# A change to a kernel

A Trainium2 kernel in Tile. Each change is traced through the code before it is run; then its result is given, and at the end why.

## The inputs

From the reference program:

~~~python
D_MODEL = 2048
BATCH = 1
SEQ = 256
DEPTH = 2
CTX_LEN = 256
GRID_W = 64
D_MIX = D_MODEL
HEAD_DIM = 128
ATTN_W = D_MIX // 2
N_HEADS = ATTN_W // HEAD_DIM
N_KV_HEADS = 2
GQA_GROUP = N_HEADS // N_KV_HEADS
KV_W = N_KV_HEADS * HEAD_DIM
POOL_W = D_MIX // 4
POOL_WINDOWS = (2, 4, 8, 16)
POOL_GROUPS = len(POOL_WINDOWS)
POOL_GC = POOL_W // POOL_GROUPS
FOURIER_W = D_MIX - ATTN_W - POOL_W
FOURIER_GROUPS = 4
FOURIER_GC = FOURIER_W // FOURIER_GROUPS
OFF_Q = 0
OFF_K = OFF_Q + ATTN_W
OFF_V = OFF_K + KV_W
OFF_POOL = OFF_V + KV_W
OFF_FOURIER = OFF_POOL + POOL_W
OFF_GATE = OFF_FOURIER + FOURIER_W
IN_W = OFF_GATE + D_MIX
Q_BLOCK = 128
ROPE_THETA = 10000.0
AXIS_ROT = HEAD_DIM // 2
EPS = 1e-6
kernel_name = "hybrid_gqa_pool_fourier_prefix_dit"
_drawn_inputs = setup_inputs
def setup_inputs(seed: int = 0) -> dict:
    key = jax.random.key(seed)
    ks = jax.random.split(key, 20)
    f32 = jnp.float32
    nrm = lambda k, shape: jax.random.normal(k, shape, f32)
    return {
        "x": nrm(ks[0], (BATCH, SEQ, D_MODEL)),
        "c": nrm(ks[1], (BATCH, D_MODEL)),
        "ctx": nrm(ks[2], (BATCH, CTX_LEN, D_MODEL)),
        "c_ctx": nrm(ks[3], (D_MODEL,)),
        "ada_w": nrm(ks[4], (DEPTH, D_MODEL, 3 * D_MODEL)) * (0.5 * D_MODEL ** -0.5),
        "ada_b": nrm(ks[5], (DEPTH, 3 * D_MODEL)) * 0.01,
        "norm_g": 1.0 + 0.02 * nrm(ks[6], (DEPTH, D_MODEL)),
        "w_in": nrm(ks[7], (DEPTH, D_MODEL, IN_W)) * (D_MODEL ** -0.5),
        "q_norm_g": 1.0 + 0.02 * nrm(ks[8], (DEPTH, HEAD_DIM)),
        "k_norm_g": 1.0 + 0.02 * nrm(ks[9], (DEPTH, HEAD_DIM)),
        "pool_w": nrm(ks[10], (DEPTH, POOL_GROUPS, POOL_GC, POOL_GC)) * (POOL_GC ** -0.5),
        "pool_scale": 1.0 + 0.02 * nrm(ks[11], (DEPTH, POOL_W)),
        "fourier_w": nrm(ks[12], (DEPTH, FOURIER_GROUPS, FOURIER_GC, FOURIER_GC)) * (FOURIER_GC ** -0.5),
        "w_out": nrm(ks[13], (DEPTH, D_MIX, D_MODEL)) * (D_MIX ** -0.5),
        "final_norm_g": 1.0 + 0.02 * nrm(ks[14], (D_MODEL,)),
    }
def setup_inputs(seed=0):
    import zlib
    import numpy as np
    out = dict(_drawn_inputs(seed))
    spreads = {}
    factors = {'ctx': 5.366,
     'ada_b': 8.0,
     'norm_g': 8.0,
     'q_norm_g': 8.0,
     'k_norm_g': 8.0,
     'pool_scale': 8.0,
     'final_norm_g': 2.787}
    for name, (base, spread) in spreads.items():
        noise = np.random.default_rng([zlib.crc32(name.encode()), seed]).standard_normal(out[name].shape)
        drawn = base * np.exp(spread * noise) if base else spread * noise
        out[name] = __import__('jax').numpy.asarray(drawn.astype(out[name].dtype))
    for name, factor in factors.items():
        out[name] = (out[name] * factor).astype(out[name].dtype)
    return out
~~~

## The kernel

This version passes the check below. Parts that the changes do not touch are left out, as marked.

~~~python
import math
from contextlib import ExitStack
import numpy as np
import concourse.bacc as bacc
import concourse.bass as bass
import concourse.tile as tile
from concourse import mybir
from concourse._compat import with_exitstack
from concourse.bass_utils import run_bass_kernel_spmd
F32 = mybir.dt.float32
F32R = mybir.dt.float32r
I32 = mybir.dt.int32
BF16 = mybir.dt.bfloat16
AF = mybir.ActivationFunctionType
ALU = mybir.AluOpType
AX = mybir.AxisListType
P = 128
D = 2048
KT = D // P
N = 256
C = 256
T = N + C
NH = 8
EPS = 1e-6
WINDOWS = (2, 4, 8, 16)
AHEAD = 400
ST = 4
KS = 8
ND = (0, 0, 0, 0, 0, 1, 1, 1, 1, 1)
KG = 4
NE = 3
DLOW = -60
LAG_K = 13.0
PFK, QK, Q0 = 2, 1, 1
RATE = 14
LOOK = 42
LATE = 40
WIDE = 3
TJ = 2
T2 = 11
LEAD = 3
LAG_S, LAG_T, LAG_E, LAG_Q = 4.3, 1.4, 5.6, 0.0
GROUPS = (1, 1, 2, 2, 2, 2, 2, 2, 1, 1)
LOW = -400
CHAIN = 200
PRE = 6
FILL = ((1.69, 1.5, 0.55, 1.43, 1.0), (0.04, 1.61, 0.01, 0.66, 0))
VB, VG, VF, VS, VC, VW = 0, 96, 128, 144, 152, 184
# ... lines 49 to 72 left out
):
    nc = tc.nc
    V, S, G, PE = nc.vector, nc.scalar, nc.gpsimd, nc.tensor
    const = ctx.enter_context(tc.tile_pool(name="const", bufs=1))
    hp = ctx.enter_context(tc.tile_pool(name="hp", bufs=1))
    ap_ = ctx.enter_context(tc.tile_pool(name="ap", bufs=1))
    wp = ctx.enter_context(tc.tile_pool(name="wp", bufs=3))
    t2p = ctx.enter_context(tc.tile_pool(name="t2p", bufs=T2))
    sp = ctx.enter_context(tc.tile_pool(name="sp", bufs=4))
    mm = ctx.enter_context(tc.tile_pool(name="mm", bufs=4, space=bass.MemoryType.PSUM))
    sm = ctx.enter_context(tc.tile_pool(name="sm", bufs=4, space=bass.MemoryType.PSUM))
    late = {"f4": ctx.enter_context(tc.tile_pool(name="f4p", bufs=4))}
    count = [0]
    def name(s):
        count[0] += 1
        return f"{s}_{count[0]}"
    def t2(s, shape=(P, 512), dt=F32):
        return t2p.tile(list(shape), dt, tag="t2", name=name(s))
    def mmt():
        return mm.tile([P, 512], F32, tag="mm", name=name("mm"))
    def smt():
        return sm.tile([P, 512], F32, tag="sm", name=name("sm"))
    vt = const.tile([P, VW], F32, name="vt")
    nc.sync.dma_start(vt, vec)
    abq = const.tile([P, 2, 2, KT, 2], F32, name="abq")
    xk = [ap_.tile([P, 4, T], F32, tag=f"A{g}", name=f"x0_{g}") for g in range(4)]
    def load_x(g, n):
        for j in range(0, 4, n):
            nc.sync.dma_start(xk[g][:, j : j + n], xT[:, 4 * g + j : 4 * g + j + n])
    idt = const.tile([P, P], F32, name="idt")
    ones = const.tile([P, P], F32, name="ones")
    V.memset(ones, 1.0)
    epst = const.tile([P, 1], F32, name="epst")
    V.memset(epst, EPS)
    acc = const.tile([P, 64, 2, 2], F32, name="acc")
    V.memset(acc, 0.0)
    ab = [const.tile([P, 2, KT, 2], F32, name=f"ab{l}") for l in range(2)]
    gate = [const.tile([P, KT, 2], F32, name=f"gate{l}") for l in range(2)]
# ... lines 111 to 114 left out
    def silu(dst, src, tmp):
        S.activation(tmp, src, AF.Tanh, scale=0.5)
        V.tensor_scalar(tmp, tmp, 1.0, 0.5, op0=ALU.add, op1=ALU.mult)
        V.tensor_mul(dst, tmp, src)
    def split(src, hi, lo):
        i = S.copy(hi, src)
        V.tensor_sub(lo, src, hi.bitcast(F32))
        return i
    def wpiece(ap, shape):
        with tc.high_priority(offset=ahead[0]):
            raw = wp.tile(list(shape), F32, tag="raw", name=name("raw"))
            nc.sync.dma_start(raw, ap)
            hi = wp.tile(list(shape), F32R, tag="whi", name=name("whi"))
            lo = wp.tile(list(shape), F32R, tag="wlo", name=name("wlo"))
            pace[0] = split(raw, hi, lo)
        return hi, lo
    pace = [None]
    ahead = [0]
    def store_cb(cvk, tp):
        PE.transpose(tp, cvk, idt)
        crow = t2("crow", (32, P))
        S.copy(crow, tp)
        dp = ctx.enter_context(tc.tile_pool(name="dp", bufs=1, space=bass.MemoryType.DRAM))
        cd = dp.tile([32, P], F32, name="cd")
        late["store"] = lambda: nc.sync.dma_start(cd, crow)
        late["cd"] = cd.rearrange("(v k) p -> v (k p)", v=2)
        late["gd"] = dp.tile([KT, P], F32, name="gd")
    def ada_units():
# ... lines 143 to 150 left out
        for seg in segs:
            h = seg[0][1]
            with tc.high_priority(offset=LOW):
                cbt = rp.tile([P, 2, 1024], F32, tag="cbt", bufs=1, name=name("cbt"))
                for v in range(2 if seg[0][0] < 48 else 1):
                    nc.sync.dma_start(cbt[:, v], late["cd"][v, 1024 * h : 1024 * h + 1024].partition_broadcast(P))
            for u, _ in seg:
                with tc.high_priority(offset=LOW):
                    raw = rp.tile([P, 1024], F32, tag="araw", bufs=3, name=name("araw"))
                    d = nc.sync.dma_start(raw, adar[u, h])
                    tc.add_manual_dep(
                        d.ins, pace[0].ins.name, mybir.DependencyInfo(mybir.DependencyClass.Sync, mybir.DependencyReason.DATA)
                    )
                    for v in range(2 if u < 48 else 1):
                        junk = rp.tile([P, 1024], BF16, tag="ajunk", bufs=1, name=name("ajunk"))
# ... lines 166 to 172 left out
    def fill(n=1):
        owed[0] += n
        while owed[0] >= 1 and done[0] < 128:
            owed[0] -= 1
            if next(ada, None) is not None:
                done[0] += 1
    def fill_to(n):
        while done[0] < n:
            fill()
        owed[0] = 0.0
    def ada_cols(dst, u0, b0):
        n = KT
        V.tensor_reduce(dst, acc[:, u0 : u0 + n].rearrange("p u h v -> p u v h"), axis=AX.X, op=ALU.add)
        V.tensor_add(dst, dst, adab[:, b0 : b0 + n].unsqueeze(2).to_broadcast([P, n, 2]))
    def scale_cols(dst, l):
        V.tensor_scalar(dst, dst, 1.0, None, op0=ALU.add)
        V.tensor_mul(dst, dst, ng[:, l * KT : (l + 1) * KT].unsqueeze(2).to_broadcast([P, KT, 2]))
    def rstd_row(ss, r):
        S.activation(r, ss, AF.Sqrt, bias=epst, scale=1.0 / D)
        V.reciprocal(r, r)
        return r
    def rsqrt_small(ss, n, final):
        v = sp.tile([P, n], F32, tag="nv", name=name("nv"))
        V.tensor_scalar(v, ss, 1.0 / P, EPS, op0=ALU.mult, op1=ALU.add)
        y = sp.tile([P, n], F32, tag="ny", name=name("ny"))
        t = sp.tile([P, n], F32, tag="nt", name=name("nt"))
        yi, vi = y.bitcast(I32), v.bitcast(I32)
        V.tensor_scalar(yi, vi, 1, None, op0=ALU.logical_shift_right)
        V.tensor_scalar(yi, yi, -1, 0x5F3759DF, op0=ALU.mult, op1=ALU.add)
        for i in range(3):
            f = final if i == 2 else 1.0
            V.scalar_tensor_tensor(t, y, -0.5 * f, y, op0=ALU.mult, op1=ALU.mult)
            V.tensor_mul(t, t, v)
            V.scalar_tensor_tensor(y, t, 1.5 * f, y, op0=ALU.add, op1=ALU.mult)
        return y
    class H:
        def __init__(self, nt, tag, rot=0):
            self.both = [hp.tile([P, 2, nt], F32R, tag=f"h{(k + rot) % KT}", name=name(tag)) for k in range(KT)]
            self.hi = [t[:, 0] for t in self.both]
            self.lo = [t[:, 1] for t in self.both]
    def make_h(h, k, x, rstd, l, vs=(0, 1)):
        xn = x if vs == (1,) else t2("xn", (P, T))
        al = slice(vs[0] * N, vs[-1] * N + N)
        V.tensor_mul(xn[:, al], x[:, al], rstd[:, al])
        for v in vs:
            c = slice(v * N, v * N + N)
            a1, a0 = ab[l][:, 1, k, v : v + 1], ab[l][:, 0, k, v : v + 1]
            if l == 1:
                S.activation(xn[:, c], xn[:, c], AF.Identity, bias=a0, scale=a1)
            else:
                V.tensor_scalar(xn[:, c], xn[:, c], a1, a0, op0=ALU.mult, op1=ALU.add)
        split(xn[:, al], h.hi[k][:, al], h.lo[k][:, al])
    class Side:
        def __init__(self):
            self.q, self.t = [], 0.0
        def add(self, key, gen, delay, after=None):
            self.q.append([key, gen, self.t + delay, after])
        def step(self, e):
            try:
                cost, lag = next(e[1])
                self.t += cost
                e[2] = self.t + lag
            except StopIteration:
                self.q.remove(e)
        def tick(self, dt):
            self.t += dt
            for e in self.q[:WIDE]:
                if e[2] <= self.t and not any(o[0] == e[3] for o in self.q):
                    self.step(e)
                    return
        def finish(self, key):
            while any(e[0] == key for e in self.q):
                self.step(self.q[0])
    side = Side()
    def b_piece(h, accs, kk, hi, lo, ks=0):
        for tt, a in enumerate(accs):
            c = slice(tt * P, tt * P + P)
            for j in range(2):
                k = 2 * kk + j
                mm3(a, h.hi[k][:, c], h.lo[k][:, c], hi[:, j], lo[:, j], k == ks, k == KT - 1)
                side.tick(0.64)
    def b_chunk(l, ch, h, ntt, nfill, ks=0):
        accs = [mmt() for _ in range(ntt)]
        for kk in range(ks // 2, 8):
            hi, lo = wpiece(wb[l, ch, kk], (P, 2, 512))
            b_piece(h, accs, kk, hi, lo, ks)
            fill(nfill)
        return accs
    def a_tile(w, h, order, nt, nfill, ks=0):
        a = mmt()
        for half in range(ks // 8, 2):
            j0 = max(0, ks - 8 * half)
            hi, lo = wpiece(w[half, :, j0:], (P, 8 - j0, P))
            for j in range(j0, 8):
                k = order[half * 8 + j]
                s0, s1 = half * 8 + j == ks, half * 8 + j == 15
                if nt == N:
                    PE.matmul(a.rearrange("p (s n) -> p s n", s=2), hi[:, j - j0], h.both[k][:, :, :N], start=s0, stop=False)
                    PE.matmul(a[:, :N], lo[:, j - j0], h.hi[k][:, :N], start=False, stop=s1)
                else:
                    mm3(a[:, :nt], hi[:, j - j0], lo[:, j - j0], h.hi[k][:, :nt], h.lo[k][:, :nt], s0, s1)
                if nt == T or j % 2:
                    side.tick(0.64)
            fill(nfill)
        return a
    def evac_tok(accs, ntt, ncol=512):
        hi, lo = pair8(ntt, (512,))
        with tc.high_priority(offset=AHEAD):
            for tt in range(ntt):
                split(accs[tt], hi[:, tt], lo[:, tt])
        return hi, lo
    def pair8(n, rest):
        q8 = late["q8"]
        if n == 4:
            return [q8.tile([P, n, *rest], F32R, tag="q8", name=name("q8")) for _ in range(2)]
        t = q8.tile([P, 2, n, *rest], F32R, tag="q8", name=name("q8"))
        return t[:, 0], t[:, 1]
    def mm3(o, ah, al, bh, bl, start=True, stop=True):
        PE.matmul(o, ah, bh, start=start, stop=False)
        PE.matmul(o, ah, bl, start=False, stop=False)
        PE.matmul(o, al, bh, start=False, stop=stop)
# ... lines 294 to 297 left out
        def second(g, zs):
            y = smt()
            PE.matmul(y[:, :nt], pwt[:, g], zs, start=True, stop=True)
            for s in range(nst):
                V.scalar_tensor_tensor(
                    mixed[2][:, g, off + s * N : off + s * N + N], y[:, s * N : s * N + N], psc[:, l * 4 + g : l * 4 + g + 1], it[:, g],
                    op0=ALU.mult, op1=ALU.mult,
                )
# ... lines 306 to 322 left out
    def f4(s, shape, dt=F32R):
        return late["f4"].tile(list(shape), dt, tag="f4", name=name(s))
    def fourier_loads(l):
        fwt = t2("fw", (P, 512))
        nc.sync.dma_start(fwt, fw[l])
        cct = t2("cct", (P, 2, P))
        nc.sync.dma_start(cct, cc)
        tabs.update(fw=(fwt, cct))
    def pool_tables(l):
        pwt = t2("pw", (P, 4, P))
        nc.sync.dma_start(pwt, pw[l])
        it = f4("icnt", (P, 4, N), F32)
        nc.sync.dma_start(it, icnt)
        br = []
        for g in range(4):
            bt = t2("band", (P, 2, N))
            nc.sync.dma_start(bt, band[g])
            if g % 2 == 0:
                b2 = f4("bandr", (P, 2, 2, N))
            br.append(b2[:, g % 2])
            S.copy(br[g], bt)
        tabs.update(p=(pwt, it, br))
    def fourier_tables(l):
# ... lines 346 to 348 left out
        dr = wp.tile([P, 2, N], F32, tag="raw", name=name("dft"))
# ... lines 350 to 355 left out
        for i in range(2):
            f = smt()
            PE.matmul(f, cct[:, i], fwt, start=True, stop=True)
            fs = 1.0 / math.sqrt(N * P)
            S.activation(fh[:, i], f, AF.Copy, scale=fs)
            V.scalar_tensor_tensor(fl[:, i], f, fs, fh[:, i].bitcast(F32), op0=ALU.mult, op1=ALU.subtract)
            yield 0.85, 0.0
    def fourier_branch(l, u, mixed, off, nst):
# ... lines 364 to 367 left out
        def second(g, z):
# ... lines 369 to 375 left out
            ws = t2("w", (P, nst, H2))
            S.copy(ws, wv)
            d = mixed[3][:, g, off : off + nt].rearrange("p (s n) -> p s n", s=nst)
            S.copy(d[:, :, 0 : H2 + 1 : H2], yv[:, :, 0 : H2 + 1 : H2])
            V.tensor_add(d[:, :, 1:H2], yv[:, :, 1:H2], ws[:, :, 1:])
            V.tensor_sub(d[:, :, H2 + 1 :], yv[:, :, 1:H2], ws[:, :, 1:])
# ... lines 382 to 395 left out
    def rope_tables(l):
# ... lines 397 to 400 left out
        gc = const.tile([P, 2, P], F32, tag="gc", name=name("gc"))
        V.tensor_copy(gc, gt[:, 0:4:2])
        tb_ = []
        for w in range(2):
            tb = const.tile([P, 2, 2, P], F32, tag=f"tab{w}", name=name("tab"))
# ... lines 406 to 410 left out
    def head_rstd(raws, nh, final):
        ss = sp.tile([P, len(raws), nh], F32, tag="ss", name=name("ss"))
        for i, (tt, r) in enumerate(raws):
            sq = t2("sq", (P, nh, P))
            S.activation(sq, r.rearrange("p (h d) -> p h d", d=P), AF.Square)
            V.tensor_reduce(ss[:, i], sq, axis=AX.X, op=ALU.add)
        return rsqrt_small(ss.rearrange("p a b -> p (a b)"), len(raws) * nh, final)
    def rope_one(tt, r, nh, w):
# ... lines 419 to 434 left out
    def evac_raw(accs):
        res = []
        with tc.high_priority(offset=AHEAD):
            for tt, a in enumerate(accs):
                r = t2("raw")
                S.copy(r, a)
                res.append((tt, r))
        return res
    def k_prep(kraw, kT):
        yk = head_rstd(kraw, 2, 1.0)
        kos = [rope_one(tt, r, 2, 1) for tt, r in kraw]
        for tt, ko in enumerate(kos):
            for hh in range(2):
                S.activation(ko[:, hh], ko[:, hh], AF.Copy, scale=yk[:, 2 * tt + hh : 2 * tt + hh + 1])
        yield 0.0, LAG_K
        for (tt, r), ko in zip(kraw, kos):
            tp = smt()
            for hh in range(2):
                PE.transpose(tp[:, hh * P : hh * P + P], ko[:, hh], idt)
            c = slice(tt * P, tt * P + P)
            split(tp[:, : 2 * P].rearrange("p (h n) -> p h n", h=2), kT[0][:, :, c], kT[1][:, :, c])
            yield 0.21, 0.8
    def q_prep(qraw, qT, rq):
        rq.append(head_rstd(qraw, 4, P ** -0.5))
        for tt, r in qraw:
            qo = rope_one(tt, r, 4, 0)
            yield 0.0, 3.0 if tt == 0 else 1.0
            tp = smt()
            for hh in range(4):
                PE.transpose(tp[:, hh * P : hh * P + P], qo[:, hh], idt)
            c = slice(tt * P, tt * P + P)
            split(tp.rearrange("p (h n) -> p h n", h=4), qT[0][:, :, c], qT[1][:, :, c])
            yield 0.43, 0.0
    def attention(g, qt, qT, rq, kT, vv, mixed, off):
        rq = rq[0]
        kts = range(4) if qt < 2 else range(2, 4)
        k0, nk = kts[0] * P, len(kts) * P
        c = slice(qt * P, qt * P + P)
        ck = slice(k0, k0 + nk)
        cg = slice(g * P, g * P + P)
        ps = []
        nm = sp.tile([P, 3, 4], F32, tag="nm", name=name("nm"))
        for h in range(4):
            s = smt()
            mm3(s[:, :nk], qT[0][:, h, c], qT[1][:, h, c], kT[0][:, g, ck], kT[1][:, g, ck])
            V.tensor_reduce(nm[:, 0, h : h + 1], s[:, :nk], axis=AX.X, op=ALU.max, negate=True)
            V.tensor_mul(nm[:, 1, h : h + 1], nm[:, 0, h : h + 1], rq[:, 4 * qt + h : 4 * qt + h + 1])
            p = t2("p")
            S.activation(
                p[:, :nk], s[:, :nk], AF.Exp, bias=nm[:, 1, h : h + 1], scale=rq[:, 4 * qt + h : 4 * qt + h + 1],
                accum_out=nm[:, 2, h : h + 1],
            )
            V.reciprocal(nm[:, 2, h : h + 1], nm[:, 2, h : h + 1])
            S.activation(p[:, :nk], p[:, :nk], AF.Copy, scale=nm[:, 2, h : h + 1])
            ps.append(p)
            yield 0.64 * nk / T, LAG_S if h == 3 else LAG_Q
        o = smt()
        prev = None
        def pv(i, kt, ph, pl):
            mm3(o, vv[0][:, kt, cg], vv[1][:, kt, cg], ph, pl, i == 0, i == len(kts) - 1)
        for i, kt in enumerate(kts):
            tp = smt()
            for h in range(4):
                PE.transpose(tp[:, h * P : h * P + P], ps[h][:, i * P : i * P + P], idt)
            ph, pl = t2("pth", (P, 512), F32R), t2("ptl", (P, 512), F32R)
            split(tp, ph, pl)
            if prev:
                yield 0.43, 0.0
                pv(*prev)
                yield 0.64, LAG_T
            else:
                yield 0.43, LAG_T + 0.5
            prev = (i, kt, ph, pl)
        pv(*prev)
        S.copy(mixed[g][:, :, off + qt * P : off + qt * P + P], o.rearrange("p (h n) -> p h n", h=4))
        yield 0.64, 0.0
    def layer(l, h, xs, chunk0):
# ... lines 512 to 517 left out
        else:
            mixed = xs
        accs, early, part, gpart = chunk0()
        for g in (2, 3) if l == 0 else ():
            mixed[g] = ap_.tile([P, 4, T], F32, tag=f"A{g}", name=name("mix"))
        ahead[0] = AHEAD
        u = evac_tok(accs, ntt)
        eg = {m: gate_evac(a, nt) for m, a in early.items()}
        side.add("pool", pool_branch(l, u, mixed, off, nst), LAG_E)
        side.add("ft", fourier_tables(l), 0.0)
        if l == 1:
            side.finish("ss")
            mc = make_ctx()
            next(mc)
        def gated(m, th):
            mx = mixed[m // 4][:, m % 4, off : off + nt]
            V.scalar_tensor_tensor(mx, mx, 0.5, th, op0=ALU.mult, op1=ALU.mult)
        accs = b_chunk(l, 1, h, ntt, FILL[l][0], KS if l == 0 else 0)
        side.finish("pool")
        side.finish("ft")
        for m, th in eg.items():
            gated(m, th)
        if l == 0:
            with tc.high_priority(offset=AHEAD):
                for tt in range(ntt):
                    V.tensor_add(part[:, tt], part[:, tt], accs[tt])
            accs = [part[:, tt] for tt in range(ntt)]
        u = evac_tok(accs, ntt)
        if l == 0:
            mixed[1] = ap_.tile([P, 4, T], F32, tag="A1", name=name("mix"))
        if l == 1:
            list(mc)
        side.add("four", fourier_branch(l, u, mixed, off, nst), LAG_E)
        accs = b_chunk(l, 2, h, 4, FILL[l][1])
        side.finish("four")
        kT = f4("kh", (P, 2, T)), f4("kl", (P, 2, T))
        vv = f4("vh", (P, 4, 2 * P)), f4("vl", (P, 4, 2 * P))
        kraw = []
        with tc.high_priority(offset=AHEAD):
            for tt, a in enumerate(accs):
                r = t2("kraw", (P, 256))
                S.copy(r, a[:, 0:256])
                kraw.append((tt, r))
                split(a[:, 256:512], vv[0][:, tt], vv[1][:, tt])
        side.add("k", k_prep(kraw, kT), 0.0)
        if l == 0:
            for i in range(NE):
                m, gp = 8 + NE + i, gpart[:, i]
                a = a_tile(wg[l, m], h, list(range(KT)), nt, FILL[l][3], KG)
                with tc.high_priority(offset=AHEAD):
                    V.tensor_add(gp, gp, a)
                gated(m, gate_evac(gp, nt))
                eg[m] = None
            mixed[0] = ap_.tile([P, 4, T], F32, tag="A0", name=name("mix"))
        for g in range(2):
            accs = b_chunk(l, 3 + g, h, ntt, FILL[l][2])
            qraw = evac_raw(accs)
            if l == 0:
                side.finish("a0")
                qT = pair8(4, (T,))
            else:
                qT = [a.rearrange("p a (b n) -> p (a b) n", b=2) for a in pair8(2, (2 * N,))]
            rq = []
            side.add(f"q{g}", q_prep(qraw, qT, rq), LAG_E, "k")
            for qt in range(ntt):
                side.add(f"a{g}", attention(g, qt, qT, rq, kT, vv, mixed, off), 0.0, f"q{g}")
        korder = list(range(8, 16)) + list(range(8))
        for m in korder:
            if m not in eg:
                th = gate_evac(a_tile(wg[l, m], h, list(range(KT)), nt, FILL[l][3]), nt)
                if m < 8:
                    side.finish(f"a{m // 4}")
                gated(m, th)
        m = H(nt, "m", 8)
        for k in korder:
            split(mixed[k // 4][:, k % 4, off : off + nt], m.hi[k], m.lo[k])
        if l == 0:
            xs = [None] * 4
            for g in (2, 3, 0, 1):
                xs[g] = ap_.tile([P, 4, T], F32, tag=f"A{g}", name=name("x1"))
                nc.sync.dma_start(xs[g], xT[:, 4 * g : 4 * g + 4])
        fill_to(32 if l == 0 else 128)
# ... lines 600 to 603 left out
        rstd = const.tile([P, nt], F32, tag="rstd", name=name("rstd"))
        def finish(k, a, ss_):
            n0, n1 = ss_[0] * N, ss_[-1] * N + N
            for s in ss_:
                x = xs[k // 4][:, k % 4, s * N : s * N + N]
                V.scalar_tensor_tensor(x, a[:, s * N - n0 : s * N - n0 + N], gate[l][:, k, s : s + 1], x, op0=ALU.mult, op1=ALU.add)
            x = xs[k // 4][:, k % 4, n0:n1]
            sq = accv[:, n0:n1] if k == 0 else t2("sq", (P, nt))[:, n0:n1]
            S.activation(sq, x, AF.Square)
            if k == 1:
                dum = sp.tile([P, 1], F32, tag="dum", name=name("dum"))
# ... lines 615 to 617 left out
            elif k:
                def total():
                    ss = smt()[:, : n1 - n0]
                    PE.matmul(ss, ones, accv[:, n0:n1], start=True, stop=False)
                    PE.matmul(ss, ones, sq, start=False, stop=True)
                    rstd_row(ss, rstd[:, n0:n1])
                return total
# ... lines 625 to 631 left out
        for s in range(2):
            a = mmt()
            c = slice(s * N, s * N + N)
            for half, (hi, lo) in enumerate(ws):
                for j in range(8):
                    kk = korder[half * 8 + j]
                    mm3(a[:, :N], hi[:, j], lo[:, j], m.hi[kk][:, c], m.lo[kk][:, c], half + j == 0, half * 8 + j == 15)
                    if s == 1 and half == 0 and j == TJ:
                        late["between"](xs, rstd, total)
            total = finish(k, a, (s,))
        def later():
            yield 0.0, 3.0
            total()
            yield 0.4, 0.0
        side.add("ss", later(), 0.0)
        return xs, rstd
    def out_tok(xs, m, korder):
        q8, rp = late["q8"], late["rp"]
        res = [q8.tile([P, D], F32, tag="q8", name=name("res")) for _ in range(2)]
        grow = rp.tile([P, D], F32, tag="cbt", bufs=1, name="grow")
        frow = [rp.tile([P, 1024], F32, tag="araw", bufs=3, name=name("frow")) for _ in range(2)]
        for i, f in enumerate(frow):
            nc.sync.dma_start(f, fgr[0, 1024 * i : 1024 * i + 1024].partition_broadcast(P))
        gp = smt()
        gc = sp.tile([P, KT], F32, tag="gcol", bufs=1, name="gcol")
        V.tensor_copy(gc, gate[1][:, :, 0])
        PE.transpose(gp[:KT, :P], gc, idt)
        gr = t2("gr", (KT, P))
        S.copy(gr, gp[:KT, :P])
        nc.sync.dma_start(late["gd"], gr)
        nc.sync.dma_start(grow, late["gd"].rearrange("k p -> (k p)").partition_broadcast(P))
        dum = sp.tile([P, 1], F32, tag="dum", name=name("dum"))
        S.activation(dum, epst, AF.Sqrt)
        def turn():
            for g in range(4):
                for tt in range(2):
                    tp = smt()
                    for j in range(4):
                        PE.transpose(tp[:, j * P : j * P + P], xs[g][:, j, tt * P : tt * P + P], idt)
                    S.copy(res[tt][:, 512 * g : 512 * g + 512], tp)
                    yield 0.43, 1.0
        side.add("turn", turn(), 2.0)
        rt = [sp.tile([P, 2], F32, tag=f"rt{tt}", bufs=1, name=f"rt{tt}") for tt in range(2)]
        ss = [sp.tile([P, 4], F32, tag=f"ssq{tt}", bufs=1, name=f"ssq{tt}") for tt in range(2)]
        def rows(a, tt, kk, hi, lo):
            c = slice(tt * P, tt * P + P)
            for j in range(2):
                k = korder[2 * kk + j]
                mm3(a, m.hi[k][:, c], m.lo[k][:, c], hi[:, j], lo[:, j], 2 * kk + j == 0, 2 * kk + j == KT - 1)
                side.tick(0.64)
        def evac(a, ch, tt):
            c = slice(512 * ch, 512 * ch + 512)
# ... lines 684 to 689 left out
            if ch < 3:
                S.activation(sq, x, AF.Square, accum_out=ss[tt][:, ch : ch + 1])
                V.tensor_mul(x, x, f)
                if ch == 2:
                    r = rt[tt]
                    V.tensor_reduce(r[:, 0:1], ss[tt][:, :3], axis=AX.X, op=ALU.add)
                    V.tensor_scalar(r[:, 0:1], r[:, 0:1], 1.0 / D, EPS, op0=ALU.mult, op1=ALU.add)
                return
            r = rt[tt]
# ... lines 699 to 711 left out
        for ch in range(3):
            accs = [mmt() for _ in range(2)]
            for kk in range(8):
                hi, lo = wpiece(wot[ch, kk], (P, 2, 512))
                for tt in range(2):
                    rows(accs[tt], tt, kk, hi, lo)
            if ch == 0:
                side.finish("turn")
            for tt in range(2):
                evac(accs[tt], ch, tt)
        accs = [mmt() for _ in range(2)]
        ws = []
        for i in range(8 + LEAD):
            if i < 8:
                if i % 5 < 2:
                    with tc.high_priority(offset=ahead[0]):
                        raw = wp.tile([P, 2, 512], F32, tag="raw", name=name("raw"))
# ... lines 729 to 733 left out
                    ws.append(wpiece(wot[3, i], (P, 2, 512)))
                rows(accs[0], 0, i, *ws[i])
            if i == 7:
                evac(accs[0], 3, 0)
            if i >= LEAD:
                rows(accs[1], 1, i - LEAD, *ws[i - LEAD])
        evac(accs[1], 3, 1)
    def gate_evac(a, nt):
        with tc.high_priority(offset=AHEAD):
            th = t2("th", (P, nt))
            g = a[:, :nt]
            if nt == N:
                g = t2("gs", (P, N))
                S.copy(g, a[:, N:])
                V.tensor_add(g, g, a[:, :N])
            S.activation(th, g, AF.Tanh, scale=0.5)
            V.scalar_tensor_tensor(th, th, 1.0, g, op0=ALU.add, op1=ALU.mult)
        return th
    for g in range(3):
        load_x(g, 2)
    cq = [f4("cq", (P, 2, 512), F32) for _ in range(2)]
    h0 = H(T, "h")
    def startup():
        st = tc.tile_pool(name="st", bufs=ST)
        with st as st:
            cs = st.tile([P, KT, 32], F32, tag="cs", bufs=1, name="cs")
            V.memset(cs, 0.0)
            ctmp = st.tile([P, 2 * KT], F32, tag="ctmp", bufs=1, name="ctmp")
            cv = vt[:, VC : VC + 2 * KT]
            S.activation(ctmp, cv, AF.Tanh, scale=0.5)
            dum = sp.tile([P, 1], F32, tag="dum", name="dum0")
            root = S.activation(dum, ctmp[:, 0:1], AF.Sqrt, bias=epst, scale=0.0)
            V.tensor_scalar(ctmp, ctmp, 1.0, 0.5, op0=ALU.add, op1=ALU.mult)
            V.tensor_mul(cs[:, :, 0:2], ctmp.rearrange("p (k v) -> p k v", v=2), cv.rearrange("p (k v) -> p k v", v=2))
            cvk = st.tile([P, 2, KT], F32, tag="cvk", bufs=1, name="cvk")
            V.tensor_copy(cvk, cs[:, :, 0:2].rearrange("p k v -> p v k"))
            rstd = const.tile([P, T], F32, tag="rstd", name="rstd0")
            ss = [smt(), mmt()]
            def stats(g):
                q = [t2("sq") for _ in range(4)]
                for j in range(4):
                    x = xk[g][:, j]
                    if j == 3:
                        V.tensor_mul(q[j], x, x)
                    else:
                        i = S.activation(q[j], x, AF.Square)
                        if g == 0 and j == 0:
                            tc.add_manual_dep(
                                i.ins, root.ins.name, mybir.DependencyInfo(mybir.DependencyClass.NoSync, mybir.DependencyReason.DATA)
                            )
                    if j % 2:
                        V.tensor_add(q[j - 1], q[j - 1], q[j])
                pairs = [(o, c, j) for o, c in zip(ss, halves) for j in (0, 2)]
                for o, c, j in pairs if g == 3 else sorted(pairs, key=lambda e: e[2]):
                    PE.matmul(o[:, :N], ones, q[j][:, c], start=g == 0 and j == 0, stop=g == 3 and j == 2)
            halves = [slice(v * N, v * N + N) for v in range(2)]
            def norm():
                stats(3)
                for o, c in zip(ss, halves):
                    S.activation(rstd[:, c], o[:, :N], AF.Sqrt, bias=epst, scale=1.0 / D)
                for c in halves:
                    V.reciprocal(rstd[:, c], rstd[:, c])
                V.tensor_scalar(adab[:, KT : 2 * KT], adab[:, KT : 2 * KT], 1.0, None, op0=ALU.add)
            first = [mmt() for _ in range(4)]
            early = {}
            gfirst = [smt() for _ in range(NE)]
            accs = []
            part = ap_.tile([P, 4, T], F32, tag="A1", name="part")
            gpart = ap_.tile([P, 4, T], F32, tag="A0", name="gpart")
            backlog, jobs = [], []
            def rows(ready, ch, bs, k, i, b, s0, s1):
                for t, a in enumerate(bs):
                    c = slice(t * P, t * P + P)
                    for n_, (x_, w_) in enumerate(((h0.hi[k], b[0]), (h0.hi[k], b[1]), (h0.lo[k], b[0]))):
                        backlog.append((ready, a, x_[:, c], w_[:, i], s0 and n_ == 0, s1 and n_ == 2))
            def pick(ap, w, k0, n):
                return wpiece(ap[k0 // 2, :, k0 % 2 : k0 % 2 + n], (P, n, w))
            def main(ready, ch, k0, n):
                if ch == 0 and k0 == 0:
                    accs.extend(mmt() for _ in range(4))
                b = pick(wb[0, ch], 512, k0, n)
                for i in range(n):
                    k = k0 + i
                    rows(ready, ch, accs if ch == 0 else first, k, i, b, k == 0, k == (KT if ch == 0 else KS) - 1)
            def gates(ready, w, k0, n):
                if w == 1 and k0 == 0:
                    early.update({8 + i: smt() for i in range(NE)})
                e = pick(wgs[w], NE * P, k0, n)
                for i in range(n):
                    k = k0 + i
                    for t in range(NE):
                        c = slice(t * P, t * P + P)
                        o = early[8 + t] if w else gfirst[t]
                        for n_, (x_, w_) in enumerate(((h0.hi[k], e[0]), (h0.lo[k], e[0]), (h0.hi[k], e[1]))):
                            backlog.append((ready, o, w_[:, i, c], x_, k == 0 and n_ == 0, k == (KT if w else KG) - 1 and n_ == 2))
            def save(dst, src):
                for t, a in enumerate(src):
                    S.copy(dst[:, t], a)
            def work(n):
                while n > 0 and (backlog or jobs):
                    while jobs and len(backlog) < LOOK:
                        f, *a = jobs.pop(0)
                        f(*a)
                    if not backlog or backlog[0][0] > now[0]:
                        return
                    _, o, lt, r, s0, s1 = backlog.pop(0)
                    PE.matmul(o, lt, r, start=s0, stop=s1)
                    if s1 and o is first[-1]:
                        save(part, first)
                    if s1 and o is gfirst[-1]:
                        save(gpart, gfirst)
                    n -= 1
            now = [0]
            def queue(ready, k0, gs):
                for f, kl in ((main, KS), (gates, KG)):
                    jobs.append((f, ready, (k0 < kl) == (f is main), k0, gs))
                for f, kl in ((main, KS), (gates, KG)):
                    if k0 + gs == kl:
                        for k in range(0, kl, 2):
                            jobs.append((f, ready, f is gates, k, 2))
            k0 = 0
            start = [sum(GROUPS[:j]) * P * 4096 for j in range(len(GROUPS))]
            def dvec(j):
                gs, k0, n = GROUPS[j], sum(GROUPS[:j]), P * GROUPS[j] * 1024
                for e in range(ND[j]):
                    if ND[j - 1] < ND[j] and not used[e]:
                        used[e] = True
                        for v in range(2):
                            nc.sync.dma_start(cq[e][:, v], late["cd"][v, 1536 - 512 * e : 2048 - 512 * e].partition_broadcast(P))
                    raw = st.tile([P, 2 * gs, 512], F32, tag="a0", name=name("a0"))
                    pi = start[j] + (3 - e) * n
                    nc.sync.dma_start(raw, ada0[pi : pi + n].rearrange("(p b r) -> p b r", b=2 * gs, r=512))
                    with tc.high_priority(offset=DLOW):
                        for q in range(2 * gs):
                            for v in range(2):
                                V.scalar_tensor_tensor(
                                    t2("junk") if v == 0 else raw[:, q], raw[:, q], 1.0, cq[e][:, v], op0=ALU.mult, op1=ALU.mult,
                                    accum_out=abq[:, e, q // gs, k0 + q % gs, v : v + 1],
                                )
            used = [False, False]
            def piece(j, kk):
                n, w_ = P * GROUPS[j] * 1024, 256 * GROUPS[j]
                raw = st.tile([P, 4, w_], F32, tag="a0", name=name("a0"))
                pi = start[j] + kk * n
                nc.sync.dma_start(raw, ada0[pi : pi + n].rearrange("(p k n) -> p k n", k=4, n=w_))
                return raw
            def ada_part(a, raw, kk, first_, last, w_):
                for i in range(4):
                    PE.matmul(
                        a[32 * i : 32 * i + 32, :w_], cs[:, 4 * kk + i], raw[:, i], start=first_, stop=last, tile_position=(0, 32 * i)
                    )
            def warm(n):
                for _ in range(n):
                    PE.matmul(first[3][:, :P], ones, ones, start=True, stop=True)
            with tc.manual_schedule(engines={mybir.EngineType.PE}):
                for g in range(3):
                    stats(g)
                for j, gs in enumerate(GROUPS):
                    a = smt()
                    w_ = 256 * gs
                    npc = 4 - ND[j]
                    raws = []
                    for kk in range(npc):
                        if j == 0 and kk == 1:
                            load_x(3, 1)
                        if j == 1 and kk == 3:
                            late["store"]()
                        if kk == npc - 1 and j + 1 < len(GROUPS):
                            dvec(j + 1)
                        raws.append(piece(j, kk))
                        now[0] = 4 * j + kk + 4 - npc
                        if kk + 4 - npc == (PFK if j else 3):
                            queue(4 * j + 4 + (QK if j else Q0), k0, gs)
                        if j == 0 and kk == 2:
                            norm()
                        if j == 0 and kk == 3:
                            nc.sync.dma_start(idt, ident)
                        ada_part(a, raws[kk], kk, kk == 0, kk == npc - 1, w_)
                        if j == 1 and kk < 2:
                            warm(3 - 2 * kk)
                        work(RATE * gs // 2)
                    with tc.high_priority(offset=CHAIN if j == 0 else 0):
                        ev = t2("ev")
                        S.copy(ev[:, :w_], a[:, :w_])
                        if j:
                            work(4)
                        else:
                            warm(3)
                        for q in range(2 * gs):
                            PE.transpose(a[:, q * P : q * P + P], ev[:, q * P : q * P + P], idt)
                        if j:
                            work(4)
                        else:
                            store_cb(cvk, a[:32, 2 * P : 3 * P])
                            warm(2)
                        red = sp.tile([P, 2, gs, 2], F32, tag="red", name=name("red"))
                        V.tensor_reduce(
                            red.rearrange("p w k v -> p (w k) v"), a[:, :w_].rearrange("p (q g r) -> p q r g", g=4, r=32)[:, :, 0:2, :],
                            axis=AX.X, op=ALU.add,
                        )
                        dst = ab[0][:, :, k0 : k0 + gs]
                        bias = adab[:, : 2 * KT].rearrange("p (w k) -> p w k", w=2)[:, :, k0 : k0 + gs]
                        for e in range(ND[j]):
                            V.tensor_add(red, red, abq[:, e, :, k0 : k0 + gs])
                        V.tensor_add(dst, red, bias.unsqueeze(3).to_broadcast([P, 2, gs, 2]))
                        V.tensor_mul(dst[:, 1], dst[:, 1], ng[:, k0 : k0 + gs].unsqueeze(2).to_broadcast([P, gs, 2]))
                        for i in range(gs):
                            k = k0 + i
                            for vs in ((0,), (1,)) if k == 0 else ((0, 1),):
                                make_h(h0, k, xk[k // 4][:, k % 4], rstd, 0, vs)
                    k0 += gs
                now[0] = 10 ** 6
                work(LATE)
                pool_tables(0)
                fourier_loads(0)
                work(10 ** 6)
                rope_tables(0)
        late["q8"] = ctx.enter_context(tc.tile_pool(name="q8p", bufs=2))
        late["rp"] = ctx.enter_context(tc.tile_pool(name="rp", bufs=2))
        fill(PRE)
        return accs, early, part, gpart
    def between(xs, rstd, total):
        fill_to(96)
        ada_cols(ab[1][:, 0], 16, 48)
        ada_cols(ab[1][:, 1], 32, 64)
        scale_cols(ab[1][:, 1], 1)
        late["h1"] = h1 = H(T, "h")
        total()
        for k in range(KT):
            make_h(h1, k, xs[k // 4][:, k % 4], rstd, 1, (0,))
# ... lines 964 to 967 left out
    def make_ctx():
        for k in (8, 9, 10, 11, 12, 13, 14, 15, 0, 1, 2, 3, 4, 5, 6, 7):
            make_h(h1, k, x1[k // 4][:, k % 4], rstd1, 1, (1,))
            if k in (11, 15):
                yield
    late["make_ctx"] = make_ctx
    layer(1, h1, xs, lambda: (b_chunk(1, 0, h1, 2, 0), {}, None, None))
def _order():
    h = N // 2
    return np.concatenate([np.arange(h + 1), N - np.arange(1, h)])
def _tables():
# ... lines 979 to 981 left out
    icnt = np.zeros((P, 4, N), np.float32)
    for gi, win in enumerate(WINDOWS):
        lo = np.clip(t - win // 2, 0, N - 1)
        hi = np.clip(t + (win - win // 2) - 1, 0, N - 1)
# ... lines 986 to 1006 left out
def _layout(x, c, ctx, c_ctx, ada_w, ada_b, norm_g, w_in, q_norm_g, k_norm_g, pool_w, pool_scale, fourier_w, w_out, final_norm_g):
# ... lines 1008 to 1010 left out
    def cols(a):
        return a.reshape(-1, P).T
# ... lines 1013 to 1017 left out
    )
    ps, k0 = [], 0
    for gs, nd in zip(GROUPS, ND):
        c = slice(k0 * P, (k0 + gs) * P)
        a0 = np.concatenate([ada_w[0, :, :D][:, c], ada_w[0, :, D : 2 * D][:, c]], 1)
        for q in range(4):
            w = a0[512 * q : 512 * q + 512]
            ps.append((w.reshape(512, 2 * gs, P).transpose(2, 1, 0) if q >= 4 - nd else w.reshape(4, P, 256 * gs).transpose(1, 0, 2)).reshape(-1))
        k0 += gs
    t["ada0"] = np.concatenate(ps, 0)
    ar = np.concatenate([ada_w[0, :, 2 * D :], ada_w[1]], 1)
# ... lines 1029 to 1037 left out
    def sw(g):
        return g.reshape(2, 2, 2, 32)[:, :, ::-1].reshape(2, P)
# ... lines 1040 to 1045 left out
_NAMES = ["xT", "vec", "ada0", "adar", "wb", "wg", "wo", "wot", "fgr", "wgs", "gqk", "pw", "fw", "rope", "band", "icnt", "dft0", "cc", "ident"]
def _result(y):
    return np.ascontiguousarray(y.reshape(N, D)[np.argsort(_order())]).reshape(1, N, D)
def kernel(**inputs):
# ... lines 1050 to 1052 left out
    for n in _NAMES:
        a = arrays[n]
        feeds[f"in_{n}"] = a
        args[n] = nc.dram_tensor(f"in_{n}", a.shape, mybir.dt.from_np(a.dtype), kind="ExternalInput").ap()
    args["out"] = nc.dram_tensor("out_0", (2, P, D), F32, kind="ExternalOutput").ap()
# ... lines 1058 to 1062 left out
~~~

## The check

Each version is built for the chip and then run in the instruction-level simulator with its race detector on. The run must end, and the outputs must be finite and agree with the reference within bounds. A version can fail by a data race, a semaphore race, a deadlock, NaN or inf, wrong values, a read of memory that it has not written, or a refusal by the build. The simulator fills memory that was never written with NaN and refuses most reads of bytes that still belong to an earlier tile. Tile gives a tile its slot at its first write; tiles of one tag take their slots in the order in which the code first writes them, while other ready work may be reordered; a deadlock over slots is found when the kernel is built. The race detector takes semaphore waits and drains, with what follows from them, as order. Queue order serves between TensorE's matmuls and transposes, except in the row-tile case below; on another engine it does not order a compute instruction's write after an earlier compute instruction's read, whatever the distance. It also counts as data races, when nothing orders them, two engines on one PSUM bank and 32-partition quadrant, reads included; two matmuls from different row tiles of one tiling mode into one bank and quadrant; and two Pool instructions in which different Q7 cores both read or both write the same 16 partitions, the cores being counted from each operand's start partition. A wait on an engine's compute instruction covers its earlier compute instructions. Most reads of SBUF or PSUM bytes last written under another tensor's name are refused, padding included.

## Change 1, to the kernel above

~~~diff
--- before.py
+++ after.py
@@ -25,9 +25,9 @@
 WINDOWS = (2, 4, 8, 16)
 AHEAD = 400
 ST = 4
-KS = 8
+KS = 4
 ND = (0, 0, 0, 0, 0, 1, 1, 1, 1, 1)
-KG = 4
+KG = 2
 NE = 3
 DLOW = -60
 LAG_K = 13.0
@@ -578,7 +578,7 @@
             else:
                 qT = [a.rearrange("p a (b n) -> p (a b) n", b=2) for a in pair8(2, (2 * N,))]
             rq = []
-            side.add(f"q{g}", q_prep(qraw, qT, rq), LAG_E, "k")
+            side.add(f"q{g}", q_prep(qraw, qT, rq), LAG_E + (1.5 if l == 0 else 0.0), "k")
             for qt in range(ntt):
                 side.add(f"a{g}", attention(g, qt, qT, rq, kT, vv, mixed, off), 0.0, f"q{g}")
         korder = list(range(8, 16)) + list(range(8))
@@ -749,8 +749,8 @@
             S.activation(th, g, AF.Tanh, scale=0.5)
             V.scalar_tensor_tensor(th, th, 1.0, g, op0=ALU.add, op1=ALU.mult)
         return th
-    for g in range(3):
-        load_x(g, 2)
+    for g in range(4):
+        load_x(g, 2 if g < 3 else 1)
     cq = [f4("cq", (P, 2, 512), F32) for _ in range(2)]
     h0 = H(T, "h")
     def startup():
@@ -886,16 +886,16 @@
                 for _ in range(n):
                     PE.matmul(first[3][:, :P], ones, ones, start=True, stop=True)
             with tc.manual_schedule(engines={mybir.EngineType.PE}):
+                warm(10)
                 for g in range(3):
                     stats(g)
+                norm()
                 for j, gs in enumerate(GROUPS):
                     a = smt()
                     w_ = 256 * gs
                     npc = 4 - ND[j]
                     raws = []
                     for kk in range(npc):
-                        if j == 0 and kk == 1:
-                            load_x(3, 1)
                         if j == 1 and kk == 3:
                             late["store"]()
                         if kk == npc - 1 and j + 1 < len(GROUPS):
@@ -904,11 +904,11 @@
                         now[0] = 4 * j + kk + 4 - npc
                         if kk + 4 - npc == (PFK if j else 3):
                             queue(4 * j + 4 + (QK if j else Q0), k0, gs)
-                        if j == 0 and kk == 2:
-                            norm()
                         if j == 0 and kk == 3:
                             nc.sync.dma_start(idt, ident)
                         ada_part(a, raws[kk], kk, kk == 0, kk == npc - 1, w_)
+                        if j == 0 and kk < 3:
+                            warm(2)
                         if j == 1 and kk < 2:
                             warm(3 - 2 * kk)
                         work(RATE * gs // 2)
~~~

### Trace

**Step 1. The diff, hunk by hunk.**
- `KS = 8` becomes 4 and `KG = 4` becomes 2. These set how many k rows go into `first` (mm banks) and `gfirst` (sm banks) before `save` copies them to `part` (tag A1) and `gpart` (tag A0). They also set the later `ks` arguments.
- `q_prep` delay: plus 1.5 for l == 0.
- `load_x(3, 1)` moves from the j == 0 loop to the front; it writes `xk[3]`, tag A3.
- `warm(10)` comes before the stats; it writes `first[3][:, :P]`.
- `norm()` moves to before the group loop; it touches `ss`, `rstd` and `adab`.
- `warm(2)` is added after `ada_part` for j == 0, kk < 3.

**Step 2. The new warm calls.** The operands are `ones`, which `V.memset(ones, 1.0)` writes first. The target `first[3]` is in an mm bank. Do they damage a partial sum? Real rows into `first` have ready value `4*0 + 4 + Q0 = 5`. They start at j = 1, kk = 1, where `warm(3 - 2 * kk)` is issued before `work`. At k == 0 the matmul has `start=True` over 512 columns, which by the Trainium skill's PSUM page clears the bits over the whole bank and overwrites. The ones products therefore vanish. `ada_part` writes another bank with full K, so no second row tile is involved.

**Step 3. mm slots, four of them.** The new first-write order is `first[3]`, `ss[1]`, `first[0]`, `first[1]`, `first[2]`. The fifth needs `ss[1]`, whose readers are the Sqrt activations in `norm()`. These depend only on stats matmuls that precede the loop, so the slot is freed. This closes.

**Step 4. The moved `norm()` and load.** `stats(3)` reads `xk[3]`, now loaded in front by `load_x(g, 2 if g < 3 else 1)`. All eight matmuls per group accumulate into `ss` with start at g == 0 and stop at g == 3, in PE order. `rstd` is ready before the first `make_h`. `halves` and `first` exist before the `with`. The `adab` definition is in a part left out, but only the time of its add changes. No fault here.

**Step 5. The k bookkeeping with KS = 4, KG = 2.** Groups start at k0 = 0, 1, 2, 4, 6, 8, 10, 12, 14, 15. `k0 + gs == kl` holds for KG at k0 = 1, gs = 1 and for KS at k0 = 2, gs = 2. Both catch-up loops run: gates with k = 0, n = 2; main with k = 0 and 2. Start falls at k == 0 and stop at kl - 1 or KT - 1. The sums are complete. The later users are `a_tile(..., KG)` with ks = 2, giving j0 = 2 in half 0, and `b_chunk(..., KS)` with ks = 4, starting at kk = 2. Both have start flags that match (the first lines of the `wg` layout are left out).

**Step 6. Where do the saved sums go?** `part = ap_.tile(..., tag="A1")` and `gpart = ap_.tile(..., tag="A0")` come from a pool with `bufs=1`. Those slots first belong to `xk[1]` and `xk[0]`, tags `f"A{g}"`. `gpart` gets its slot at its first write, in `save(gpart, gfirst)`, once every access of `xk[0]` is over. The accesses of `xk[0]` include `make_h(h0, k, xk[k // 4][:, k % 4], ...)` for k = 0..3. With KG = 4 the save followed rows for k = 3, which need `h0.hi[3]` and so come after the last read. With KG = 2 it follows k = 1. Does anything on PE wait for that save before k = 2 and 3 are made?

**Step 7. The PE order by count.** `RATE * gs // 2` is 7 for gs = 1 and 14 for gs = 2.
- j = 0 queues main n=1 (4*3 = 12) and gates n=1 (3*3 = 9), ready 5. They are issued at j = 1, kk = 1, 2, 3 as 7 + 7 + 7 = 21.
- j = 1 queues at kk = 2, with ready `4 + 4 + 1 = 9`: main 12, gates into `gfirst` 9 (k = 1, which is `KG - 1`, so stop), then gates catch-up 18 into `early`.
- After j = 1, `work(4)` returns, since 9 > now = 7.
- j = 2 has k0 = 2, gs = 2, npc = 4. At kk = 0, now = 8 and nothing is issued. At kk = 1, now = 9, and 14 matmuls go: 12 main and 2 of gates. At kk = 2, 14 more go: the last 7 gates, then `save(gpart, gfirst)`, then 7 matmuls into `early[8]`, `early[9]` and `early[10]`.
- Only then does kk = 3 put the last `ada_part` of group 2 on PE, followed by its transposes.

PE is under `tc.manual_schedule(engines={mybir.EngineType.PE})`, so this order is fixed.

**Step 8. sm slots at j = 2, kk = 2.** There are four. `a` of j = 2, first written at kk = 0, holds one, and `gfirst[0..2]` hold three. `ss[0]`, a0 and a1 had to be given up for these. So `early[8]`'s first write needs one of `gfirst[0..2]` or `a` released. Each of `gfirst[0..2]` is released by its `S.copy(dst[:, t], a)` into `gpart`. `a` is released only by the j = 2 reduce, after transposes later on PE.

**Step 9. Closing the cycle.**
- The `early[8]` matmul waits for the copy into `gpart`.
- That copy waits for slot A0, thus for `make_h` of k = 2 and 3, which read `xk[0][:, 2]` and `xk[0][:, 3]`.
- Those wait for `ab[0][:, :, 2:4]`, written from `red` of j = 2.
- `red` waits for the transposes of `a` and the kk = 3 `ada_part`, which stand behind the `early[8]` matmul on PE.

Could reordering on ScalarE or VectorE break it? No: each link is a data or slot dependency, and the PE link is manual.

**Step 10. The same for `part`.** Rows for k = 3 finish `first`, and `save(part, first)` needs A1, which `xk[1]` holds until `make_h` of k = 7, in group j = 4. The main catch-up into `accs` needs the four mm slots of `first`, and has ready 13, so it reaches PE at about j = 3. That is before the j = 4 ada work: a second cycle of the same kind, met later.

**Step 11. The remaining place.** The `q_prep` delay only shifts `Side` steps. `finish("a0")` drains the queue from its front, so the order of k, q0 and a0 stays.

**Step 12. Weighing.** The warm calls, the moved norm and the k bookkeeping hold. The lowered KG makes `gpart` claim A0 while `xk[0]` still has reads that depend on PE work placed behind matmuls waiting for the claim. The cycle is there on every schedule, and slot deadlocks are found at build. The forecast is a deadlock.

Verdict before the run: it deadlocks (chance of passing: 3 in 100).

### Result

The version deadlocked.

~~~text
DeadlockException: Deadlock detected!
Tile gpart_152 (needed by I-431, InstTensorCopy from kernel.py::831) is waiting for a slot of tag 'A0' of pool 'ap' (bufs=1); all of that tag's slots are held by x0_0_85.
Tile sm_69_341 (needed by I-434, InstMatmult from kernel.py::840) is waiting for a slot of tag 'sm' of pool 'sm' (bufs=4); all of that tag's slots are held by sm_25_148, sm_26_149, sm_27_150, sm_79_385.
Tile whi_102_506 (needed by I-508, InstTensorCopy from kernel.py::120) is waiting for a slot of tag 'whi' of pool 'wp' (bufs=3); all of that tag's slots are held by whi_73_346, whi_84_420, whi_87_437.
Tile a0_108_553 (needed by I-554, InstDMACopy from kernel.py::878) is waiting for a slot of tag 'a0' of pool 'st' (bufs=4); all of that tag's slots are held by a0_104_523, a0_89_447, a0_95_487, a0_96_493.
Tile raw_119_645 (needed by I-646, InstDMACopy from kernel.py::126) is waiting for a slot of tag 'raw' of pool 'wp' (bufs=3); all of that tag's slots are held by raw_101_504, raw_105_544, raw_110_586.
If the tiles on a line above must be live at the same time, raise bufs= for their tag or give some of them another tag.
  line 1058, in kernel: with tile.TileContext(nc) as tc:
~~~

## Trying a fix

Steps 6 to 10 found it: line one is `gpart_152` waiting for A0 under `x0_0_85`; line two is `sm_69_341` behind `gfirst`. A0 frees after k = 3, A1 after k = 7, so `KG = 2` and `KS = 4` are both the fault; 4 and 8 fit.

~~~diff
--- before.py
+++ after.py
@@ -26,7 +26,7 @@
 AHEAD = 400
 ST = 4
-KS = 4
+KS = 8
 ND = (0, 0, 0, 0, 0, 1, 1, 1, 1, 1)
-KG = 2
+KG = 4
 NE = 3
 DLOW = -60
~~~

With 4 and 8, each save follows rows whose `make_h` is the last read of `xk[0]` or `xk[1]`, so both claims can be met. The front load, early `norm()`, warm matmuls and q delay stay. `first[3]` and `ss[1]` take two of four mm slots, and `ss[1]` is released by `norm()`. The main risk is the 1.5 delay: it moves attention steps against `qraw` within eleven t2 slots. A pass is likely. Chance of passing: 87 in 100.

The patched version passed the check.

The run confirms that with `KG = 4` and `KS = 8` the build orders every instruction and the check passes; the patched version was not run on a chip. The patch cures the fault and adds no order beyond the kernel's own, but gives up the lowered constants. A destination of its own for each saved sum would be another place, if SBUF has room, untested. The `gpart_152` and `sm_69_341` lines of the message come from `KG = 2`. Neither constant was run alone.

## Why change 1 failed

The rule is in the stated check: a tile takes its slot at its first write, and the build finds the cycle. A save into a `bufs=1` tag has to come where all reads of the old tile can finish without PE work placed behind the matmuls that wait for the save. `KG = 4` and `KS = 8`, set by the last reads of `xk[0]` and `xk[1]`, protected these lines before the change.

On a chip. The build stops while the instructions are being ordered, so no program exists and nothing reaches a chip.

The trace in hindsight. Steps 6 to 8 and the cycle of step 9 decided it, and the message bears them out. One link of step 9 is false: the reads of `xk[0]` for k = 2 and 3 do not wait for `ab[0][:, :, 2:4]`. They are in `V.tensor_mul(xn[:, al], x[:, al], rstd[:, al])`, which takes only `x` and `rstd`; `ab` enters in the next instruction, on `xn`. The cycle still closes through the t2 tag. `xn` is first written after `ev` of j = 2, since tiles of one tag are first written in code order, and `S.copy(ev[:, :w_], a[:, :w_])` waits for the kk = 3 `ada_part`, which stands behind the `early[8]` matmul. The counts 12, 9, 18 and 14 recount correctly. Step 4 is false in "All eight matmuls per group": `pairs` holds two halves times j in (0, 2), so four per group.

Step 10's second cycle recounts: at j = 3 the three `work` calls place 42 matmuls, which are the 24 main and 18 gate rows with ready 13, and the `work(4)` before group 3's transposes already places an `accs` matmul. It never showed by itself, since the build stopped with `KG = 2` also in place and the patched version has `KS = 8`.

Step 4 leans on the left-out `adab` definition and step 5 on the left-out `wg` layout. The patched version keeps the warm calls, the moved norm, the front load and the added delay, and passed with them together; none was tested alone.

To carry over. When a constant moves the save of a partial sum earlier, check that the destination's single-slot tag has had its last read before that point in the fixed PE order, or at least that no read of the old tile depends, through data or through the slot order of another tag, on PE work queued behind matmuls that wait for the saved banks.
